# A change to a kernel

A Trainium2 kernel in raw Bass. Each change is traced through the code before it is run; then its result is given, and at the end why.

## The inputs

From the reference program:

~~~python
D_MODEL = 1024
BATCH = 1
SEQ = 256
DEPTH = 2
F32 = jnp.float32
EPS = 1e-6
NEG = -1e30
FORCE = 1e9
D_MIX = D_MODEL
D_LRU = D_MIX // 4
D_ATT = D_MIX // 2
D_CONV = D_MIX - D_LRU - D_ATT
LRU_BLOCKS = 4
LRU_BW = D_LRU // LRU_BLOCKS
LRU_CONV_W = 4
LRU_C = 8.0
HEAD_DIM = 64
N_HEADS = D_ATT // HEAD_DIM
N_KV = 2
GQA = N_HEADS // N_KV
KV_W = N_KV * HEAD_DIM
ROPE_THETA = 10000.0
CMP_LEN = 32
CMP_STRIDE = 16
CMP_HID = 256
SLC_LEN = 64
SLC_TOPN = 16
WINDOW = 512
Q_BLOCK = 128
CONV_K = 31
MOE_GROUPS = 4
MOE_EXPERTS = 4
MOE_TOPK = 2
MOE_HID = 512
IN_SIZES = [D_LRU, D_LRU, D_ATT, KV_W, KV_W, KV_W, KV_W, KV_W, KV_W, 3 * N_HEADS, 2 * D_CONV]
IN_COLS = sum(IN_SIZES)
kernel_name = 'hybrid_rglru_nsa_conformer_hmoe_adaln'
~~~

The reference program's inputs, by name, type and shape:

~~~text
x: float32 [1, 256, 1024]
c: float32 [1, 1024]
positions: int32 [1, 256]
ada_w: float32 [2, 1024, 6144]
ada_b: float32 [2, 6144]
norm1_g: float32 [2, 1024]
norm2_g: float32 [2, 1024]
w_in: float32 [2, 1024, 2328]
lru_conv_w: float32 [2, 4, 256]
lru_conv_b: float32 [2, 256]
lru_wa: float32 [2, 4, 64, 64]
lru_ba: float32 [2, 256]
lru_wx: float32 [2, 4, 64, 64]
lru_bx: float32 [2, 256]
lru_lambda: float32 [2, 256]
cmp_k_w1: float32 [2, 2048, 256]
cmp_k_w2: float32 [2, 256, 64]
cmp_v_w1: float32 [2, 2048, 256]
cmp_v_w2: float32 [2, 256, 64]
cmp_pos_k: float32 [2, 32, 64]
cmp_pos_v: float32 [2, 32, 64]
cnv_dw_w: float32 [2, 31, 256]
cnv_dw_b: float32 [2, 256]
cnv_ln_g: float32 [2, 256]
cnv_ln_b: float32 [2, 256]
out_norm_g: float32 [2, 1024]
w_out: float32 [2, 1024, 1024]
moe_rg_w: float32 [2, 1024, 4]
moe_rg_b: float32 [2, 4]
moe_re_w: float32 [2, 4, 1024, 4]
moe_re_b: float32 [2, 4, 4]
moe_w_gate: float32 [2, 4, 4, 1024, 512]
moe_w_up: float32 [2, 4, 4, 1024, 512]
moe_w_down: float32 [2, 4, 4, 512, 1024]
final_norm_g: float32 [1024]
~~~

## The kernel

This version passes the check below. Parts that the changes do not touch are left out, as marked.

~~~python
import numpy as np
import concourse.bass as bass
from concourse import mybir
from contextlib import ExitStack
P = 128
D = 1024
S = 256
TT = S // P
L = 2
KD = D // P
D_LRU, D_ATT, D_CONV = 256, 512, 256
HD, NH, NKV = 64, 8, 2
GQA = NH // NKV
CMP_LEN, CMP_STRIDE, CMP_HID = 32, 16, 256
NCMP = (S - CMP_LEN) // CMP_STRIDE + 1
LRU_W, CONV_K = 4, 31
NG, NE, FH = 4, 4, 512
EPS = 1e-6
NEG = -1e30
THETA = 10000.0
# ... lines 21 to 27 stand in the diff
def layout(fields):
    at, out = 0, {}
# ... lines 30 to 57 left out
    put("iota", np.tile(p + 1, (P, 1)))
# ... lines 59 to 85 left out
class Waits:
    def __init__(self):
        self.n, self.turn, self.per, self.start = {}, None, {}, {}
    def __call__(self, name, by=1):
        self.n[name] = self.n.get(name, 0) + by
        return self.now(name)
    def now(self, name):
        if self.turn is None:
            return self.n[name]
        return self.turn * self.per[name] + self.n[name]
    def loop(self, turn, per):
        self.turn, self.per, self.start = turn, per, dict(self.n)
    def end(self, turns):
        for name, n in self.n.items():
            if n != self.start.get(name, 0):
# ... lines 101 to 119 stand in the diff
def place(l, name):
# ... lines 121 to 127 stand in the diff
        def sb(name, shape, dt=f32):
            return ctx.enter_context(nc.sbuf_tensor(name, shape, dt))
        def sems(names, prefix=""):
            return {n: ctx.enter_context(nc.semaphore(prefix + n)) for n in names}
# ... lines 132 to 134 left out
        x = sb("x", [P, TT, D])
        xn = sb("xn", [P, TT, D])
        hT = sb("hT", [P, KD, S])
# ... lines 138 to 144 stand in the diff
        sc = sb("sc", [P, KD])
        stat = sb("stat", [P, 8])
# ... lines 147 to 153 left out
        vwin = sb("vwin", [P, TT, P + 3 * NH])
        gates = sb("gates", [P, TT, NH, 3])
# ... lines 156 to 164 stand in the diff
        mx = sb("mx", [P, NH, 4])
        sums = sb("sums", [P, TT, 3, NH])
        coef = sb("coef", [P, TT, 3, NH])
        cmx = sb("cmx", [P, NH])
        we = sb("we", [P, TT, NE])
        rt = sb("rt", [P, 256])
        flag = sb("flag", [1, 2], i32)
        sel = sb("sel", [P, TT, P])
        selT = sb("selT", [P, TT, P])
        wslot = sb("wslot", [P, NE])
        gcur = sb("gcur", [P, 8])
# ... lines 176 to 184 stand in the diff
        otmp = hT[:, 6:8, :].rearrange("p a b -> p (a b)")
        scmp = hT[:, 4, 0:NH * NCMP]
# ... lines 187 to 197 left out
        bank = [ctx.enter_context(nc.psum_tensor(f"bank{i}", [P, 512], f32)) for i in range(8)]
        opsum = bank[6:8]
        q = sems(SEMS + PASS_SEMS)
        second = [sems(PASS_SEMS, f"second{l}_") for l in range(L)]
        loaded = [ctx.enter_context(nc.semaphore(f"loaded{i}")) for i in range(NSLOT)]
        loaded2 = [[ctx.enter_context(nc.semaphore(f"second{l}_loaded{i}")) for i in range(3)] for l in range(L)]
        def C(name, rows=P):
            return const[:rows, CONST[name][0]:CONST[name][1]]
        def W(l, name):
            return param[l][:, PARAM[name][0]:PARAM[name][1]]
        def abank(k):
            return bank[(k - 1) % 3]
        def dbank(k):
            return bank[3 + (k - 1) % 3]
        ident, ones = C("ident"), C("ones")
# ... lines 213 to 216 left out
        def k3(ap, k):
            return ap.rearrange("p (k n) -> p k n", k=k)
# ... lines 219 to 225 stand in the diff
                return m[name], value
            return m[name], turn * TURNS[name] + (value - back * TURNS[name])
        @block.tensor
        def _(pe):
            n = Waits()
            mm = nc.tensor.matmul
# ... lines 232 to 239 left out
            def proj_tok(b, l, name, c0, width):
                w = k3(slot_of(l, name)[:, :], KD) if name != "win" else \
                    k3(slot_of(l, name)[:, 0:KD * (C_WIN[1] - C_WIN[0])], KD)
                for t in range(TT):
                    for k in range(KD):
                        last = mm(b[:, t * width:(t + 1) * width], hT[:, k, t * P:(t + 1) * P],
                                  w[:, k, c0:c0 + width], start=(k == 0), stop=(k == KD - 1))
                return last
# ... lines 248 to 265 stand in the diff
                for k in range(KD):
                    last = mm(b[:, k:k + 1], acc[:, (6 * l + part) % 3, k:D:KD], ones[:, 0:1], start=True, stop=True)
                last.then_inc(q["dve_full"], 1)
            def mod_row(part, l):
                pe.wait_ge(q["acc_ready"], n("acc_ready"))
                pe.wait_ge(q["bias_row"], n("bias_row", 16))
                for h in range(2):
                    b = act_job("row", l, part, h)
# ... lines 274 to 280 stand in the diff
                for j in range(KD // 2):
                    b = act_job("hT", l, norm, j) if j % 2 == 0 else dve_job("hT", l, norm, j)
# ... lines 283 to 286 left out
                    last.then_inc(q["act_full" if j % 2 == 0 else "dve_full"], 1)
# ... lines 288 to 293 left out
            def attention(l, t):
# ... lines 295 to 306 left out
                for i in range(NH + 3):
# ... lines 308 to 315 left out
                        nc.tensor.transpose(b[0:NH * NCMP, 0:P], scmp, ident).then_inc(q["act_full"], 1)
                    if 2 <= i < NH + 2:
                        h = i - 2
                        key = ("pT", (l * TT + t) * NH + h)
# ... lines 320 to 338 left out
                b = dve_job("ocmp", l, t)
# ... lines 340 to 417 stand in the diff
            mod_cols(0, 0)
            mod_cols(0, 1)
            for l in range(L):
                rows_to_hT(l, 0)
                arrived(l, "conv")
                for h in range(2):
                    last = proj_ch(act_job("conv", l, h), l, "conv", h * D_CONV, 2).then_inc(q["act_full"], 1)
# ... lines 425 to 546 left out
                last.then_inc(q["dve_full"], 1)
# ... lines 548 to 550 left out
                mm(b[:, 0:NG], C("tri"), oh[:, 0, :], start=True, stop=True)
                mm(b[:, NG:2 * NG], ones, oh[:, 0, :], start=True, stop=False)
# ... lines 553 to 573 stand in the diff
            A = nc.scalar.activation
            def step(ins):
                return ins.then_inc(q["act_steps"], 1)
            def own():
# ... lines 578 to 586 stand in the diff
            def row_roots():
# ... lines 588 to 591 left out
                A(stat[:, 2:4], stat[:, 0:2], ACT.Sqrt, bias=C("eps"), scale=1.0 / D).then_inc(q["norm_root"], 1)
            def rows_to_hT(norm):
                act.wait_ge(q["modcols"], n("modcols"))
                for j in (0, 2):
                    b = full()
                    for i in range(2):
                        k = 2 * j + i
# ... lines 599 to 632 stand in the diff
            A(sinT[:, :], arena[:, 0:S], ACT.Sin)
            A(cosT[:, :], arena[:, S:2 * S], ACT.Sin).then_inc(q["trig"], 1)
            act.wait_ge(q["lam_a"], n("lam_a"))
            A(ltmp[:, :, 2:4], ltmp[:, :, 0:2], ACT.Exp, scale=-1.0).then_inc(q["lam_e"], 1)
            act.wait_ge(q["lam_w"], n("lam_w"))
            A(ltmp[:, :, 8:10], ltmp[:, :, 4:6], ACT.Ln).then_inc(q["lam_ln"], 1)
            act.wait_ge(q["consts"], 16 * (1 + L))
# ... lines 640 to 646 stand in the diff
                b = full()
                A(cth, b[:, :], ACT.Tanh, scale=0.5).then_inc(q["act_free"], 1)
                evac(xlp[:, :, LRU_W - 1:])
                b = full()
                A(glg, b[:, :], ACT.Gelu_apprx_tanh).then_inc(q["act_free"], 1)
# ... lines 652 to 656 left out
                for i, dst in enumerate((thr, thi)):
                    b = full()
                    for ct in range(2):
                        last = A(dst[:, ct, :], b[:, ct * S:(ct + 1) * S], ACT.Tanh,
                                 bias=lamb[:, l, 2 + 2 * i + ct:3 + 2 * i + ct], scale=0.5)
# ... lines 662 to 665 left out
                for ct in range(2):
                    last = A(tv[:, ct, :], thr[:, ct, :], ACT.Tanh, bias=lamb[:, l, ct:ct + 1],
                             scale=lamb[:, l, ct:ct + 1])
# ... lines 669 to 677 left out
                A(crs, b[:, 0:S], ACT.Sqrt, bias=C("eps"), scale=1.0 / D_CONV).then_inc(q["act_free"], 1)
                b = full()
                A(lrs, b[:, 0:S], ACT.Sqrt, bias=C("eps"), scale=1.0 / D_LRU).then_inc(q["act_free"], 1)
# ... lines 681 to 683 left out
                for ct in range(2):
                    last = A(cacc[:, ct, :], cacc[:, ct, :], ACT.Silu, bias=W(l, "lnb")[:, ct:ct + 1],
                             scale=W(l, "lng")[:, ct:ct + 1])
# ... lines 687 to 692 stand in the diff
                      ACT.Gelu_apprx_tanh).then_inc(q["act_free"], 1)
                evac(kcmp[:, :], NKV * NCMP)
                evac(grow[:, 0:CH])
                evac(grow[:, CH:D])
                for t in range(TT):
                    w = (t + 1) * P
                    act.wait_ge(q["cmp_s"], n("cmp_s"))
                    A(scmp, scmp, ACT.Exp, scale=HD ** -0.5).then_inc(q["cmp_p"], 1)
# ... lines 701 to 715 left out
                for t in range(TT):
# ... lines 717 to 723 stand in the diff
                evac(grow[:, 0:CH])
                evac(grow[:, CH:D])
                act.wait_ge(q["lg_ready"], n("lg_ready"))
# ... lines 727 to 741 stand in the diff
            row_roots()
        @block.vector
        def _(vec):
            n = Waits()
            made = Waits()
            V = nc.vector
            def step(ins, name="dve_steps"):
                made(name)
                return ins.then_inc(q[name], 1)
            def own(name="dve_steps"):
                vec.wait_ge(q[name], made.now(name))
            def do(ins, name="dve_steps"):
                step(ins, name)
                own(name)
            def wait_drained(*key):
# ... lines 757 to 763 stand in the diff
                return V.tensor_scalar(out_, in_, s1, s2, op0, op1)
            def halves(ap):
                return ap.rearrange("p (a b) -> p a b", a=2)
            def modulation(part):
                for h in range(2):
                    name = "ada" + str(2 * part + h)
                    s, before = place(0, name)
                    vec.wait_ge(loaded[s], 16 * (before + 1))
                    w = k3(ring[s][:, :], KD)
                    dst = acc[:, part, h * CH:(h + 1) * CH]
# ... lines 774 to 832 left out
                        do(V.tensor_copy(pT[(i - 2) % 3][:, 0:2 * w], b[:, 0:2 * w]), "dve_free")
# ... lines 834 to 843 left out
                do(V.tensor_tensor(heads(oatt[t]), heads(b[:, :]), weight(0), ALU.mult), "dve_free")
# ... lines 845 to 850 left out
            gsel, own1 = rt[:, 58:60], rt[:, 158:160]
            def select_tokens():
                do(ts(gcur[:, 1:3], gsel, gcur[:, 0:1], None, ALU.is_equal))
                do(V.tensor_tensor(gcur[:, 3:5], gcur[:, 1:3], own1, ALU.mult))
# ... lines 855 to 897 stand in the diff
                for t in range(TT):
                    for h in range(2):
                        b = full()
                        dst = x[:, t, h * CH:(h + 1) * CH]
                        step(V.tensor_tensor(dst, b[:, :], dst, ALU.add), "dve_free")
                vec.wait_ge(m["dve_free"], made.now("dve_free"))
            def credits(m):
                vec.sem_inc(m["dve_free"], 3)
# ... lines 906 to 912 stand in the diff
            vec.wait_ge(q["consts"], 16 * (1 + L))
# ... lines 914 to 954 left out
            for l in range(L):
# ... lines 956 to 961 stand in the diff
                cw = W(l, "ccw").rearrange("p (a b) -> p a b", a=2)
                for j in range(CONV_K):
                    for ct in range(2):
                        if j:
                            vec.wait_ge(q["dve_steps"], made.now("dve_steps") - 1 + (j == CONV_K - 1 and ct))
# ... lines 967 to 1069 left out
                        do(V.tensor_tensor(ropa, b[:, :], grow[:, h * CH:(h + 1) * CH], ALU.mult), "dve_free")
# ... lines 1071 to 1126 left out
                do(V.memset(gcur[:, 0:1], 0.0))
                select_tokens()
# ... lines 1129 to 1134 stand in the diff
                    moe_pass(q, n, made, l, "loop")
                    n.end(NG)
                    made.end(NG)
                more = vec.value_load(flag[0:1, 0:1], min_val=0, max_val=1)
                with vec.If(more > 0):
                    m2, made2 = second[l], Waits()
                    credits(m2)
                    made2("dve_free", 3)
                    def do2(ins, name="dve_steps"):
                        ins.then_inc(m2[name], 1)
                        vec.wait_ge(m2[name], made2(name))
                    do2(V.tensor_copy(gcur[:, 0:1], rt[:, 169:170]))
                    do2(ts(own1, own1, -float(P), None, ALU.add))
                    do2(ts(gcur[:, 1:3], gsel, gcur[:, 0:1], None, ALU.is_equal))
                    do2(V.tensor_tensor(gcur[:, 3:5], gcur[:, 1:3], own1, ALU.mult))
# ... lines 1150 to 1156 stand in the diff
            do(V.reciprocal(stat[:, 4:6], stat[:, 2:4]))
            for t in range(TT):
# ... lines 1159 to 1161 left out
        def _(pool):
            made = Waits()
            made("acc_ready", 2)
            def do(ins, name="pool_steps"):
                ins.then_inc(q[name], 1)
                pool.wait_ge(q[name], made(name))
            def modulation(l, part, names, last_use):
                pool.wait_ge(*last_use)
                for h, (ring_l, name) in enumerate(names):
                    s, before = place(ring_l, name)
# ... lines 1172 to 1191 left out
                                   sem_at(q, written["cols", l, 3 + part]))
        @block.sync
        def _(sync):
# ... lines 1195 to 1225 left out
            first, rest = GROUP[:NSLOT], GROUP[NSLOT:]
            for l in range(L):
                head = HEADS[l]
                for i, name in enumerate(head):
                    if l == 0 and i < 2:
                        continue
# ... lines 1232 to 1257 stand in the diff
                            sync.wait_ge(*sem_at(second[l], used["second", l, GROUP[j - 3]]))
                        load_expert(l, name, g2, loaded2[l][j % 3])
                    for name in GROUP[-3:]:
                        sync.wait_ge(*sem_at(second[l], used["second", l, name]))
            for t in range(TT):
                sync.wait_ge(q["out_ready"], t + 1)
                sync.dma_start(out[0, t * P:(t + 1) * P, :], xn[:, t, :]).then_inc(q["stored"], 16)
# ... lines 1265 to 1324 left out
~~~

## The check

Each version is built for the chip and then run in the instruction-level simulator with its race detector on. The run must end, and the outputs must be finite and agree with the reference within bounds. A version can fail by a data race, a semaphore race, a deadlock, NaN or inf, wrong values, a read of memory that it has not written, or a refusal by the build. The simulator fills memory that was never written with NaN and refuses most reads of bytes that still belong to an earlier tile.

## Change 1, to the kernel above

~~~diff
--- before.py
+++ after.py
@@ -21,7 +21,9 @@
 LP = CMP_LEN * HD // P
 CH = 512
 SLOT = 4096
-NSLOT = 6
+NSLOT = 4
+QT = SLOT // 4
+NQ = 3
 NC6 = 6 * D
 IN_COLS = 2328
 C_CONV, C_LRU, C_Q, C_KV, C_WIN = (1816, 2328), (0, 512), (512, 1024), (1024, 1536), (1536, 1816)
@@ -101,19 +103,23 @@
                 assert n - self.start.get(name, 0) == self.per[name], (name, n - self.start.get(name, 0))
                 self.n[name] += (turns - 1) * self.per[name]
         self.turn = None
-PASS_SEMS = ("act_full", "act_free", "dve_full", "dve_free", "dve_steps", "sel_ready", "hidT_read", "ys_ready")
-TURNS = {"act_full": 1 + 2 * NE, "act_free": 1 + 2 * NE, "dve_full": 4 + NE + 4, "dve_free": 4 + NE + 4,
-         "dve_steps": 2 + 4 + 1, "sel_ready": 1, "hidT_read": NE, "ys_ready": 1}
+PASS_SEMS = ("act_full", "act_free", "dve_full", "dve_free", "dve_steps", "sel_ready", "ys_ready", "hi_ready",
+             "lo_ready", "split_free", "operand_hi", "xg_ready")
+TURNS = {"act_full": 2, "act_free": NE + 2, "dve_full": 2 + NE + 1 + 4, "dve_free": 2 + NE + NE + 1 + 4,
+         "dve_steps": 6, "sel_ready": 1, "ys_ready": 1, "hi_ready": 4 * 3 * NE, "lo_ready": 4 * 3 * NE,
+         "split_free": 4 * 3 * NE, "operand_hi": NE + 1, "xg_ready": 1}
+TURNS["act_jobs"], TURNS["dve_jobs"] = TURNS["act_free"], TURNS["dve_free"]
 SEMS = ("consts", "c_in", "x_in", "sc_ready", "bias_row", "acc_ready", "acc_read", "modcols", "norm_root", "xn_ready",
         "conv_sum", "conv_sq", "conv_sd", "conv_ln", "conv_silu", "conv_sq2", "lru_conv", "lru_at", "lru_q",
         "lru_root", "lru_sq", "rope_ready", "gate_th", "cmp_s", "cmp_p", "s_ready", "p_ready", "pT_read",
         "o_free", "att_ss", "att_root", "att_n", "y_ready", "lg_ready", "lg_exp", "top_d", "top_exp",
         "routed", "lam_a", "lam_e", "lam_w", "lam_ln", "angle", "trig", "x_done", "act_steps", "gain_in",
         "out_ready", "stored", "pool_steps")
-OWN = ("ada4", "conv", "lru", "q", "kv", "ada5", "win", "cmpk", "cmpv", "ada6", "ada7", "ada8", "ada9", "ada10",
+OWN = ("conv", "lru", "q", "ada4", "kv", "win", "ada5", "ada6", "cmpk", "cmpv", "ada7", "ada8", "ada9", "ada10",
        "ada11")
 HEADS = [(("ada0", "ada1", "ada2", "ada3") if l == 0 else ()) + OWN +
          (("next0", "next1", "out0", "out1", "next2", "next3") if l < L - 1 else ("out0", "out1")) for l in range(L)]
+GATHER = ((0, 1, 2), (3, 4, 5), (6, 7))
 GROUP = ("g0", "u0", "g1", "u1", "d0", "g2", "u2", "d1", "g3", "u3", "d2", "d3")
 BEFORE = [sum(len(HEADS[i]) + NG * len(GROUP) for i in range(l)) for l in range(L)]
 TURN = len(GROUP) // NSLOT
@@ -121,7 +127,7 @@
     c = BEFORE[l] + (HEADS[l].index(name) if name in HEADS[l] else len(HEADS[l]) + GROUP.index(name))
     return c % NSLOT, c // NSLOT
 def build(nc, d, out):
-    f32, i32 = mybir.dt.float32, mybir.dt.int32
+    f32, i32, f32r = mybir.dt.float32, mybir.dt.int32, mybir.dt.float32r
     ALU, ACT, X = mybir.AluOpType, mybir.ActivationFunctionType, mybir.AxisListType.X
     ctx = ExitStack()
     with ctx:
@@ -138,7 +144,6 @@
         yT = sb("yT", [P, KD, S])
         acc = sb("acc", [P, 3, D])
         grow = sb("grow", [P, D])
-        brow = sb("brow", [1, D])
         cols = sb("cols", [P, 4, KD])
         amul = sb("amul", [P, 2, KD])
         scin = sb("scin", [P, KD])
@@ -156,9 +161,13 @@
         hidc = sb("hidc", [P, 2, 2, NKV * NCMP])
         kcmp = sb("kcmp", [P, NKV * NCMP])
         vcmp = sb("vcmp", [NCMP, NKV, HD])
-        vblk = sb("vblk", [NH * NCMP, NH, HD])
         xlp = sb("xlp", [P, 2, LRU_W - 1 + S])
         vp = sb("vp", [P, 2, CONV_K - 1 + S])
+        vblk = vp[:, :, :].rearrange("p a b -> p (a b)")[0:NH * NCMP, 0:NH * HD].rearrange("p (h e) -> p h e", h=NH)
+        wh = [sb(f"wh{i}", [P, QT], f32r) for i in range(NQ)]
+        wl = [sb(f"wl{i}", [P, QT], f32r) for i in range(NQ)]
+        xgh, xgl = (sb(name, [P, KD, P], f32r) for name in ("xgh", "xgl"))
+        hidTh, hidTl = ([sb(f"{name}{i}", [P, FH], f32r) for i in range(2)] for name in ("hidTh", "hidTl"))
         cacc = sb("cacc", [P, 2, S])
         lamb = sb("lamb", [P, L, 6])
         ltmp = sb("ltmp", [P, L, 12])
@@ -176,9 +185,9 @@
         arena = sb("arena", [P, 3072])
         silu = [arena[:, 0:512], arena[:, 512:1024]]
         hid = [arena[:, 1024:1536], arena[:, 1536:2048]]
-        hidT = [arena[:, 2048:2560], arena[:, 2560:3072]]
+        xg = arena[:, 2048:3072].rearrange("p (k c) -> p k c", c=P)
         ys = raw[:, 0:4, :].rearrange("p a b -> p (a b)")
-        xg = yT[:, 0:4, :].rearrange("p a (b c) -> p (a b) c", c=P)
+        brow = {2: xn[0:1, 1, :], 5: arena[0:1, 2 * D:3 * D]}
         sp = [arena[:, 512 * i:512 * (i + 1)] for i in range(3)]
         pT = [arena[:, 1536 + 512 * i:2048 + 512 * i] for i in range(3)]
         oatt = [hT[:, 2 * t:2 * t + 2, :].rearrange("p a b -> p (a b)") for t in range(TT)]
@@ -219,7 +228,7 @@
         def slot_of(l, name):
             return ring[place(l, name)[0]]
         block = ctx.enter_context(nc.Block())
-        written, drained, used = {}, {}, {}
+        written, drained, used, bank_of = {}, {}, {}, {}
         def sem_at(m, mark, turn=None, back=0):
             name, value = mark
             if turn is None:
@@ -248,18 +257,22 @@
             def arrived(l, name):
                 s, before = place(l, name)
                 pe.wait_ge(loaded[s], 16 * (before + 1))
-            def act_job(*key):
-                pe.wait_ge(q["act_free"], n("act_free"))
-                k = n.n["act_free"]
-                written[key], drained[key] = ("act_full", k), ("act_free", k + 3)
-                return abank(k)
-            def dve_job(*key):
-                pe.wait_ge(q["dve_free"], n("dve_free"))
-                k = n.n["dve_free"]
-                written[key], drained[key] = ("dve_full", k), ("dve_free", k + 3)
-                return dbank(k)
-            def wait_drained(*key):
-                pe.wait_ge(*sem_at(q, drained[key]))
+            def job(which, key, m, n, signalled):
+                full, free = which + "_full", which + "_free"
+                pe.wait_ge(m[free], n(free))
+                if signalled:
+                    n(full)
+                    written[key] = full, n.n[full]
+                k = n.n[free]
+                drained[key] = free, k + 3
+                bank_of[key] = abank(k) if which == "act" else dbank(k)
+                return bank_of[key]
+            def act_job(*key, m=q, n=n, signalled=True):
+                return job("act", key, m, n, signalled)
+            def dve_job(*key, m=q, n=n, signalled=True):
+                return job("dve", key, m, n, signalled)
+            def wait_drained(*key, m=q, n=n):
+                pe.wait_ge(*sem_at(m, drained[key], n.turn))
             def mod_cols(l, part):
                 b = dve_job("cols", l, part)
                 pe.wait_ge(q["acc_ready"], n("acc_ready"))
@@ -274,7 +287,7 @@
                     last = mm(b[:, :], ones, acc[:, (6 * l + part) % 3, h * CH:(h + 1) * CH], start=True, stop=False)
                     if h:
                         last.then_inc(q["acc_read"], 1)
-                    last = mm(b[:, :], C("ones", 1), brow[0:1, h * CH:(h + 1) * CH], start=False, stop=True)
+                    last = mm(b[:, :], C("ones", 1), brow[part][:, h * CH:(h + 1) * CH], start=False, stop=True)
                     last.then_inc(q["act_full"], 1)
             def rows_to_hT(l, norm):
                 pe.wait_ge(q["xn_ready"], n("xn_ready"))
@@ -340,78 +353,84 @@
                 wait_drained("pcT", l, t)
                 mm(b[:, :], pcT[0:NH * NCMP, :], vblk[:, :, :].rearrange("p a b -> p (a b)"),
                    start=True, stop=True).then_inc(q["dve_full"], 1)
-            def moe_pass(m, n, l, kind, wait_chunk):
-                def act_job(*key):
-                    pe.wait_ge(m["act_free"], n("act_free"))
-                    k = n.n["act_free"]
-                    key = (kind, l) + key
-                    written[key], drained[key] = ("act_full", k), ("act_free", k + 3)
-                    return abank(k)
-                def dve_job(*key):
-                    pe.wait_ge(m["dve_free"], n("dve_free"))
-                    k = n.n["dve_free"]
-                    key = (kind, l) + key
-                    written[key], drained[key] = ("dve_full", k), ("dve_free", k + 3)
-                    return dbank(k)
-                def wait_drained(*key):
-                    pe.wait_ge(*sem_at(m, drained[(kind, l) + key], n.turn))
+            def gather(m, n, l, kind):
                 pe.wait_ge(m["sel_ready"], n("sel_ready"))
-                b = dve_job("weights")
-                for t in range(TT):
-                    last = mm(b[:, 0:NE], sel[:, t, :], we[:, t, :], start=(t == 0), stop=(t == TT - 1))
-                last.then_inc(m["dve_full"], 1)
-                b = dve_job("selT")
-                for t in range(TT):
-                    last = nc.tensor.transpose(b[:, t * P:(t + 1) * P], sel[:, t, :], ident)
-                last.then_inc(m["dve_full"], 1)
-                for ks in ((0, 1, 2, 3), (4, 5), (6, 7)):
-                    b = act_job("gather", 0) if ks[0] == 0 else dve_job("gather", ks[0])
+                for ks in GATHER:
+                    ring_of, name = (dve_job, "dve_full") if ks is GATHER[-1] else (act_job, "act_full")
+                    b = ring_of(kind, l, "gather", ks[0], m=m, n=n)
                     for i, k in enumerate(ks):
                         for t in range(TT):
                             last = mm(b[:, i * P:(i + 1) * P], xn[:, t, k:D:KD], sel[:, t, :],
                                       start=(t == 0), stop=(t == TT - 1))
-                    last.then_inc(m["act_full" if ks[0] == 0 else "dve_full"], 1)
-                wait_drained("gather", 0)
-                wait_drained("gather", 6)
-                def up(e):
-                    for c in "gu":
-                        b = act_job("g", e) if c == "g" else dve_job("u", e)
-                        wait_chunk(c + str(e))
-                        w = k3(slot_of(l, c + str(e))[:, :], KD)
-                        for k in range(KD):
-                            last = mm(b[:, :], xg[:, k, :], w[:, k, :], start=(k == 0), stop=(k == KD - 1))
-                        last.then_inc(m["act_full" if c == "g" else "dve_full"], 1)
-                        used[kind, l, c + str(e)] = written[kind, l, c, e]
-                def down(e):
-                    b = act_job("hidT", e)
-                    wait_drained("u", e)
+                    last.then_inc(m[name], 1)
+            def moe_pass(m, n, l, kind):
+                def adrain(*key, signalled=True):
+                    return act_job(kind, l, *key, m=m, n=n, signalled=signalled)
+                def vdrain(*key, signalled=True):
+                    return dve_job(kind, l, *key, m=m, n=n, signalled=signalled)
+                def selection():
+                    b = vdrain("weights")
+                    for t in range(TT):
+                        last = mm(b[:, 0:NE], sel[:, t, :], we[:, t, :], start=(t == 0), stop=(t == TT - 1))
+                    last.then_inc(m["dve_full"], 1)
+                    b = vdrain("selT")
+                    for t in range(TT):
+                        last = nc.tensor.transpose(b[:, t * P:(t + 1) * P], sel[:, t, :], ident)
+                    last.then_inc(m["dve_full"], 1)
+                def quarter(products):
+                    i = n.n.get("hi_ready", 0) % NQ
+                    pe.wait_ge(m["hi_ready"], n("hi_ready"))
+                    for w, part in ((wh[i], 0), (wh[i], 1), (wl[i], 0)):
+                        if w is wl[i]:
+                            pe.wait_ge(m["lo_ready"], n("lo_ready"))
+                        for dst, left, c, start, stop in products:
+                            last = mm(dst, left[part], w[:, c:c + CH], start=start and w is wh[i] and part == 0,
+                                      stop=stop and w is wl[i])
+                    last.then_inc(m["split_free"], 1)
+                    n("split_free")
+                def up(c, e):
+                    b = (adrain if c == "g" else vdrain)(c, e, signalled=False)
+                    for i in range(4):
+                        quarter([(b[:, :], (xgh[:, k, :], xgl[:, k, :]), (k % 2) * CH, k == 0, k == KD - 1)
+                                 for k in (2 * i, 2 * i + 1)])
+                    written[kind, l, c, e] = ("split_free", n.n["split_free"] + NQ)
+                def transpose(e):
+                    b = vdrain("hidT", e)
+                    wait_drained(kind, l, "u", e, m=m, n=n)
                     for j in range(FH // P):
                         last = nc.tensor.transpose(b[:, j * P:(j + 1) * P], hid[e % 2][:, j:FH:FH // P], ident)
-                    last.then_inc(m["act_full"], 1)
-                    wait_drained("hidT", e)
-                    wait_chunk("d" + str(e))
-                    w = k3(slot_of(l, "d" + str(e))[:, :], FH // P)
-                    for h in range(2):
-                        for j in range(FH // P):
-                            last = mm(opsum[h][:, :], hidT[e % 2][:, j * P:(j + 1) * P], w[:, j, h * CH:(h + 1) * CH],
-                                      start=(e == 0 and j == 0), stop=(e == NE - 1 and j == FH // P - 1))
-                    last.then_inc(m["hidT_read"], 1)
-                    hidT_reads[0] += 1
-                    used[kind, l, "d" + str(e)] = ("hidT_read", hidT_reads[0])
-                hidT_reads = [n.n.get("hidT_read", 0)]
-                up(0)
-                up(1)
+                    last.then_inc(m["dve_full"], 1)
+                def down(e):
+                    wait_drained(kind, l, "hidT", e, m=m, n=n)
+                    for j in range(FH // P):
+                        left = tuple(part[e % 2][:, j * P:(j + 1) * P] for part in (hidTh, hidTl))
+                        quarter([(opsum[h][:, :], left, h * CH, e == 0 and j == 0, e == NE - 1 and j == FH // P - 1)
+                                 for h in range(2)])
+                    written[kind, l, "d", e] = ("split_free", n.n["split_free"] + NQ)
+                pe.wait_ge(m["xg_ready"], n("xg_ready"))
+                up("g", 0)
+                selection()
+                up("u", 0)
+                up("g", 1)
+                transpose(0)
+                up("u", 1)
                 down(0)
-                up(2)
+                up("g", 2)
+                transpose(1)
+                up("u", 2)
                 down(1)
-                up(3)
+                up("g", 3)
+                transpose(2)
+                up("u", 3)
                 down(2)
+                transpose(3)
+                if kind == "loop":
+                    gather(m, n, l, kind)
                 down(3)
-                n.n["hidT_read"] = hidT_reads[0]
                 pe.wait_ge(m["ys_ready"], n("ys_ready"))
                 for t in range(TT):
                     for h in range(2):
-                        b = dve_job("scatter", t, h)
+                        b = vdrain("scatter", t, h)
                         mm(b[:, :], selT[:, t, :], ys[:, h * CH:(h + 1) * CH], start=True, stop=True)\
                             .then_inc(m["dve_full"], 1)
             pe.wait_ge(q["consts"], 16 * (1 + L))
@@ -553,21 +572,18 @@
                 mm(b[:, NG:2 * NG], C("tri"), oh[:, 1, :], start=False, stop=True)
                 mm(b[:, 2 * NG:3 * NG], ones, oh[:, 0, :], start=True, stop=False)
                 mm(b[:, 2 * NG:3 * NG], ones, oh[:, 1, :], start=False, stop=True).then_inc(q["dve_full"], 1)
-                def wait_chunk(name):
-                    s, before = place(l, name)
-                    pe.wait_ge(loaded[s], n.turn * (16 * TURN) + 16 * (before + 1))
+                gather(q, n, l, "first")
                 with pe.Fori(0, NG) as g:
                     n.loop(g, TURNS)
-                    moe_pass(q, n, l, "loop", wait_chunk)
+                    moe_pass(q, n, l, "loop")
                     n.end(NG)
-                n("sel_ready")
+                n("xg_ready")
                 pe.wait_ge(q["routed"], l + 1)
                 full = pe.value_load(flag[0:1, 0:1], min_val=0, max_val=1)
                 with pe.If(full > 0):
-                    def wait_chunk2(name):
-                        j = GROUP.index(name)
-                        pe.wait_ge(loaded2[l][j % 3], 16 * (j // 3 + 1))
-                    moe_pass(second[l], Waits(), l, "second", wait_chunk2)
+                    n2 = Waits()
+                    gather(second[l], n2, l, "second")
+                    moe_pass(second[l], n2, l, "second")
         @block.scalar
         def _(act):
             n = Waits()
@@ -578,9 +594,9 @@
                 act.wait_ge(q["act_steps"], n("act_steps"))
             def full():
                 act.wait_ge(q["act_full"], n("act_full"))
-                return abank(n.n["act_full"])
+                return abank(n("act_jobs"))
             def own_drain():
-                act.wait_ge(q["act_free"], n.n["act_full"] + 3)
+                act.wait_ge(q["act_free"], n.n["act_jobs"] + 3)
             def evac(dst, src_cols=512, rows=P):
                 b = full()
                 return A(dst, b[0:rows, 0:src_cols], ACT.Copy).then_inc(q["act_free"], 1)
@@ -599,34 +615,62 @@
                         last = A(hT[:, k, :], b[:, i * S:(i + 1) * S], ACT.Identity,
                                  bias=cols[:, 2 * norm, k:k + 1], scale=amul[:, norm, k:k + 1])
                     last.then_inc(q["act_free"], 1)
-            def moe_pass(m, n, l, kind):
-                def full():
+            def gather(m, n, l, kind, between=lambda: None):
+                for ks in GATHER[:-1]:
                     act.wait_ge(m["act_full"], n("act_full"))
-                    return abank(n.n["act_full"])
-                b = full()
-                for k in range(4):
-                    last = A(xg[:, k, :], b[:, k * P:(k + 1) * P], ACT.Identity,
-                             bias=cols[:, 2, k:k + 1], scale=amul[:, 1, k:k + 1])
-                last.then_inc(m["act_free"], 1)
+                    n("act_jobs")
+                    b = abank(n.n["act_jobs"])
+                    for i, k in enumerate(ks):
+                        last = A(xg[:, k, :], b[:, i * P:(i + 1) * P], ACT.Identity,
+                                 bias=cols[:, 2, k:k + 1], scale=amul[:, 1, k:k + 1])
+                    last.then_inc(m["act_free"], 1)
+                between()
+                act.wait_ge(*sem_at(m, drained[kind, l, "gather", 3], n.turn))
+                act.wait_ge(*sem_at(m, drained[kind, l, "gather", 6], n.turn))
+                A(xgh[:, :, :], xg, ACT.Copy).then_inc(m["operand_hi"], 1)
+            def moe_pass(m, n, l, kind, wait_chunk):
+                made = [0]
+                def split(quarters):
+                    for c in range(made[0], made[0] + quarters):
+                        name, i = GROUP[c // 4], c % 4
+                        if i == 0:
+                            wait_chunk(name)
+                        act.wait_ge(m["split_free"], n("split_free"))
+                        A(wh[c % NQ][:, :], slot_of(l, name)[:, i * QT:(i + 1) * QT], ACT.Copy)\
+                            .then_inc(m["hi_ready"], 1)
+                    made[0] += quarters
                 def gate(e):
                     if e >= 2 or kind == "loop":
                         act.wait_ge(*sem_at(m, drained[kind, l, "u", (e - 2) % NE], n.turn, int(e < 2)))
-                    b = full()
-                    A(silu[e % 2], b[:, :], ACT.Silu).then_inc(m["act_free"], 1)
+                    act.wait_ge(*sem_at(m, written[kind, l, "g", e], n.turn))
+                    n("act_jobs")
+                    A(silu[e % 2], bank_of[kind, l, "g", e][:, :], ACT.Silu).then_inc(m["act_free"], 1)
                 def hidden(e):
-                    b = full()
-                    A(hidT[e % 2], b[:, :], ACT.Copy).then_inc(m["act_free"], 1)
+                    act.wait_ge(*sem_at(m, written[kind, l, "hidT", e], n.turn))
+                    A(hidTh[e % 2][:, :], bank_of[kind, l, "hidT", e][:, :], ACT.Copy).then_inc(m["operand_hi"], 1)
+                split(7)
                 gate(0)
+                split(8)
                 gate(1)
                 hidden(0)
+                split(12)
                 gate(2)
                 hidden(1)
+                split(12)
                 gate(3)
                 hidden(2)
+                split(8)
                 hidden(3)
+                if kind == "loop":
+                    gather(m, n, l, kind, between=lambda: split(1))
+                else:
+                    split(1)
             def credits(m):
                 act.sem_inc(m["act_free"], 3)
+            def split_credits(m):
+                act.sem_inc(m["split_free"], NQ)
             credits(q)
+            split_credits(q)
             act.wait_ge(q["c_in"], 16)
             A(sc[:, :], scin[:, :], ACT.Silu).then_inc(q["sc_ready"], 1)
             act.wait_ge(q["angle"], n("angle"))
@@ -640,7 +684,6 @@
             for l in range(L):
                 if l:
                     act.wait_ge(q["x_done"], n("x_done"))
-                act.dma_start(brow[:, :], d["ada_b"][l:l + 1, 2 * D:3 * D]).then_inc(q["bias_row"], 16)
                 row_roots()
                 rows_to_hT(0)
                 evac(cu)
@@ -687,6 +730,8 @@
                 last.then_inc(q["conv_silu"], 1)
                 b = full()
                 A(crs2, b[:, 0:S], ACT.Sqrt, bias=C("eps"), scale=1.0 / D_CONV).then_inc(q["act_free"], 1)
+                act.wait_ge(q["y_ready"], 2 * l + 1)
+                act.dma_start(brow[2], d["ada_b"][l:l + 1, 2 * D:3 * D]).then_inc(q["bias_row"], 16)
                 for kv in range(2):
                     b = full()
                     A(hidc[:, kv, :, :], b[:, 0:64].rearrange("p (a b) -> p a b", a=2)[:, :, 0:NKV * NCMP],
@@ -717,7 +762,7 @@
                     act.wait_ge(q["att_ss"], n("att_ss"))
                     A(astat[:, t, 1:2], astat[:, t, 0:1], ACT.Sqrt, bias=C("eps"), scale=1.0 / D_ATT)\
                         .then_inc(q["att_root"], 1)
-                act.dma_start(brow[:, :], d["ada_b"][l:l + 1, 5 * D:6 * D]).then_inc(q["bias_row"], 16)
+                act.dma_start(brow[5], d["ada_b"][l:l + 1, 5 * D:6 * D]).then_inc(q["bias_row"], 16)
                 act.wait_ge(q["x_done"], n("x_done"))
                 row_roots()
                 rows_to_hT(1)
@@ -727,15 +772,25 @@
                 A(rt[:, 60:68], rt[:, 50:58], ACT.Exp).then_inc(q["lg_exp"], 1)
                 act.wait_ge(q["top_d"], n("top_d"))
                 A(rt[:, 142:144], rt[:, 140:142], ACT.Exp).then_inc(q["top_exp"], 1)
+                def wait_chunk(name):
+                    s, before = place(l, name)
+                    act.wait_ge(loaded[s], n.turn * (16 * TURN) + 16 * (before + 1))
+                def wait_chunk2(name):
+                    j = GROUP.index(name)
+                    act.wait_ge(loaded2[l][j % 3], 16 * (j // 3 + 1))
+                gather(q, n, l, "first")
                 with act.Fori(0, NG) as g:
                     n.loop(g, TURNS)
-                    moe_pass(q, n, l, "loop")
+                    moe_pass(q, n, l, "loop", wait_chunk)
                     n.end(NG)
                 act.wait_ge(q["routed"], l + 1)
                 more = act.value_load(flag[0:1, 0:1], min_val=0, max_val=1)
                 with act.If(more > 0):
+                    n2 = Waits()
                     credits(second[l])
-                    moe_pass(second[l], Waits(), l, "second")
+                    split_credits(second[l])
+                    gather(second[l], n2, l, "second")
+                    moe_pass(second[l], n2, l, "second", wait_chunk2)
             act.wait_ge(*sem_at(q, written["cols", L - 1, 4]))
             act.dma_start(acc[:, 1, :], d["final_norm_g"]).then_inc(q["gain_in"], 16)
             act.wait_ge(q["x_done"], n("x_done"))
@@ -757,7 +812,7 @@
                 vec.wait_ge(*sem_at(q, drained[key]))
             def full():
                 vec.wait_ge(q["dve_full"], n("dve_full"))
-                return dbank(n.n["dve_full"])
+                return dbank(n("dve_jobs"))
             def wait(name):
                 vec.wait_ge(q[name], n(name))
             def ts(out_, in_, s1, s2, op0, op1=ALU.bypass):
@@ -855,43 +910,86 @@
                 for t in range(TT):
                     do(ts(sel[:, t, :], C("iota"), gcur[:, 3 + t:4 + t], None, ALU.is_equal),
                        "sel_ready" if t == TT - 1 else "dve_steps")
-            def moe_pass(m, n, made, l, kind):
+            def maker(m, n, made):
+                def full():
+                    vec.wait_ge(m["dve_full"], n("dve_full"))
+                    n("dve_jobs")
+                    return dbank(n.n["dve_jobs"])
                 def step(ins, name="dve_steps"):
                     made(name)
                     return ins.then_inc(m[name], 1)
                 def do(ins, name="dve_steps"):
                     step(ins, name)
                     vec.wait_ge(m[name], made.now(name))
-                def full():
-                    vec.wait_ge(m["dve_full"], n("dve_full"))
-                    return dbank(n.n["dve_full"])
-                b = full()
-                step(V.tensor_copy(wslot[:, :], b[:, 0:NE]), "dve_free")
-                b = full()
-                step(V.tensor_copy(selT[:, :, :], b[:, 0:TT * P].rearrange("p (a b) -> p a b", a=2)), "dve_free")
-                for k0 in (4, 6):
-                    b = full()
-                    for i in range(2):
-                        k = k0 + i
-                        ins = ts(xg[:, k, :], b[:, i * P:(i + 1) * P], amul[:, 1, k:k + 1],
-                                 cols[:, 2, k:k + 1], ALU.mult, ALU.add)
-                        step(ins, "dve_free" if i else "dve_steps")
-                vec.wait_ge(m["dve_free"], made.now("dve_free"))
-                for e in range(NE):
+                return full, step, do
+            def gather(m, n, made, l, kind, between=lambda: None):
+                full, step, do = maker(m, n, made)
+                b = full()
+                for i, k in enumerate(GATHER[-1]):
+                    step(ts(xg[:, k, :], b[:, i * P:(i + 1) * P], amul[:, 1, k:k + 1], cols[:, 2, k:k + 1],
+                            ALU.mult, ALU.add), "dve_free" if i else "dve_steps")
+                between()
+                vec.wait_ge(m["operand_hi"], n("operand_hi"))
+                step(V.tensor_tensor(xgl[:, :, :], xg, xgh[:, :, :], ALU.subtract), "xg_ready")
+            def moe_pass(m, n, made, l, kind):
+                full, step, do = maker(m, n, made)
+                done = [0]
+                def rest(quarters):
+                    for c in range(done[0], done[0] + quarters):
+                        name, i = GROUP[c // 4], c % 4
+                        vec.wait_ge(m["hi_ready"], n("hi_ready"))
+                        step(V.tensor_tensor(wl[c % NQ][:, :], slot_of(l, name)[:, i * QT:(i + 1) * QT],
+                                             wh[c % NQ][:, :], ALU.subtract), "lo_ready")
+                        if i == 3:
+                            used[kind, l, name] = ("lo_ready", made.n["lo_ready"])
+                    done[0] += quarters
+                def hidden(e):
                     vec.wait_ge(*sem_at(m, drained[kind, l, "g", e], n.turn))
-                    b = full()
+                    vec.wait_ge(*sem_at(m, written[kind, l, "u", e], n.turn))
+                    n("dve_jobs")
+                    b = bank_of[kind, l, "u", e]
                     if e >= 2 or kind == "loop":
                         vec.wait_ge(*sem_at(m, written[kind, l, "hidT", (e - 2) % NE], n.turn, int(e < 2)))
                     step(V.scalar_tensor_tensor(hid[e % 2], b[:, :], wslot[:, e:e + 1], silu[e % 2],
                                                 ALU.mult, ALU.mult), "dve_free")
-                    if e == 1 and kind == "loop":
-                        do(ts(gcur[:, 0:1], gcur[:, 0:1], 1.0, None, ALU.add))
-                        do(ts(gcur[:, 1:3], gsel, gcur[:, 0:1], None, ALU.is_equal))
-                        do(V.tensor_tensor(gcur[:, 3:5], gcur[:, 1:3], own1, ALU.mult))
-                        for t in range(TT):
-                            step(ts(sel[:, t, :], C("iota"), gcur[:, 3 + t:4 + t], None, ALU.is_equal),
-                                 "sel_ready" if t == TT - 1 else "dve_steps")
-                vec.wait_ge(*sem_at(m, used[kind, l, "d" + str(NE - 1)], n.turn))
+                def hidden_rest(e):
+                    b = full()
+                    vec.wait_ge(m["operand_hi"], n("operand_hi"))
+                    step(V.tensor_tensor(hidTl[e % 2][:, :], b[:, :], hidTh[e % 2][:, :], ALU.subtract), "dve_free")
+                rest(7)
+                b = full()
+                step(V.tensor_copy(wslot[:, :], b[:, 0:NE]), "dve_free")
+                b = full()
+                step(V.tensor_copy(selT[:, :, :], b[:, 0:TT * P].rearrange("p (a b) -> p a b", a=2)), "dve_free")
+                vec.wait_ge(m["dve_free"], made.now("dve_free"))
+                rest(4)
+                hidden(0)
+                rest(4)
+                hidden_rest(0)
+                rest(4)
+                hidden(1)
+                if kind == "loop":
+                    do(ts(gcur[:, 0:1], gcur[:, 0:1], 1.0, None, ALU.add))
+                    do(ts(gcur[:, 1:3], gsel, gcur[:, 0:1], None, ALU.is_equal))
+                    do(V.tensor_tensor(gcur[:, 3:5], gcur[:, 1:3], own1, ALU.mult))
+                    for t in range(TT):
+                        step(ts(sel[:, t, :], C("iota"), gcur[:, 3 + t:4 + t], None, ALU.is_equal),
+                             "sel_ready" if t == TT - 1 else "dve_steps")
+                rest(8)
+                hidden_rest(1)
+                rest(4)
+                hidden(2)
+                rest(8)
+                hidden_rest(2)
+                rest(4)
+                hidden(3)
+                rest(4)
+                hidden_rest(3)
+                if kind == "loop":
+                    gather(m, n, made, l, kind, between=lambda: rest(1))
+                else:
+                    rest(1)
+                vec.wait_ge(*sem_at(m, written[kind, l, "d", NE - 1], n.turn))
                 for h in range(2):
                     step(V.tensor_tensor(ys[:, h * CH:(h + 1) * CH], opsum[h][:, :],
                                          grow[:, h * CH:(h + 1) * CH], ALU.mult), "ys_ready" if h else "dve_steps")
@@ -906,7 +1004,6 @@
             credits(q)
             made("dve_free", 3)
             step(V.memset(xlp[:, :, 0:LRU_W - 1], 0.0))
-            step(V.memset(vp[:, :, 0:CONV_K - 1], 0.0))
             wait("sc_ready")
             modulation(0)
             vec.wait_ge(q["x_in"], 32)
@@ -956,6 +1053,7 @@
                 if l:
                     normalize_rows()
                 rows_to_hT(0)
+                do(V.memset(vp[:, :, 0:CONV_K - 1], 0.0))
                 wait_drained("conv", l, 1)
                 do(ts(csq, cth, 0.5, 0.5, ALU.mult, ALU.add))
                 do(V.tensor_tensor(vp[:, :, CONV_K - 1:], cu, csq, ALU.mult))
@@ -1129,6 +1227,7 @@
                 wait_drained("row", l, 5, 1)
                 if l < L - 1:
                     gain_cols(l + 1, 0, "n1g")
+                gather(q, n, made, l, "first")
                 with vec.Fori(0, NG) as g:
                     n.loop(g, TURNS)
                     made.loop(g, TURNS)
@@ -1150,7 +1249,9 @@
                     for t in range(TT):
                         do2(ts(sel[:, t, :], C("iota"), gcur[:, 3 + t:4 + t], None, ALU.is_equal),
                             "sel_ready" if t == TT - 1 else "dve_steps")
-                    moe_pass(m2, Waits(), made2, l, "second")
+                    n2 = Waits()
+                    gather(m2, n2, made2, l, "second")
+                    moe_pass(m2, n2, made2, l, "second")
                 do(V.memset(gcur[:, 0:1], 0.0), "x_done")
             wait("norm_root")
             vec.wait_ge(q["gain_in"], 16)
@@ -1232,26 +1333,26 @@
                     if i >= NSLOT:
                         sync.wait_ge(*sem_at(q, used["head", l, head[i - NSLOT]]))
                     elif l:
-                        sync.wait_ge(*sem_at(q, used["loop", l - 1, rest[i]], NG - 1))
+                        sync.wait_ge(*sem_at(q, used["loop", l - 1, GROUP[i - NSLOT]], NG - 1))
                     load(l, name)
                 for i, name in enumerate(first):
                     sync.wait_ge(*sem_at(q, used["head", l, head[i - NSLOT]]))
                     load_expert(l, name, 0, loaded[place(l, name)[0]])
                 with sync.Fori(0, NG - 1) as g:
-                    for name, last in zip(rest, first):
+                    for name, last in zip(rest, GROUP):
                         sync.wait_ge(*sem_at(q, used["loop", l, last], g))
                         load_expert(l, name, g, loaded[place(l, name)[0]])
-                    for name, last in zip(first, rest):
+                    for name, last in zip(first, GROUP[-NSLOT:]):
                         sync.wait_ge(*sem_at(q, used["loop", l, last], g))
                         load_expert(l, name, g + 1, loaded[place(l, name)[0]])
-                for name, last in zip(rest, first):
+                for name, last in zip(rest, GROUP):
                     sync.wait_ge(*sem_at(q, used["loop", l, last], NG - 1))
                     load_expert(l, name, NG - 1, loaded[place(l, name)[0]])
                 sync.wait_ge(q["routed"], l + 1)
                 full = sync.value_load(flag[0:1, 0:1], min_val=0, max_val=1)
                 with sync.If(full > 0):
                     g2 = sync.value_load(flag[0:1, 1:2], min_val=0, max_val=NG - 1)
-                    for name in rest:
+                    for name in GROUP[-NSLOT:]:
                         sync.wait_ge(*sem_at(q, used["loop", l, name], NG - 1))
                     for j, name in enumerate(GROUP):
                         if j >= 3:
~~~

### Trace

1. The hunks in order.
 - Constants: NSLOT 6→4, QT=1024, NQ=3.
 - `PASS_SEMS` and `TURNS` are rewritten, OWN is reordered, GATHER is added; `place` is now mod 4.
 - Buffers: `brow` aliases xn and arena; `vblk` aliases vp; f32r tiles wh/wl, xgh/xgl, hidTh/hidTl are new; xg moves to arena 2048:3072.
 - PE: one `job` helper, separate full/free counts, `gather` moved to the end of the previous turn, three-product quarters.
 - ACT: splits weights high, gates, copies hidT high. DVE: writes the low parts and hidden.
 - ACT also moves the `brow[2]` DMA; the `brow[5]` one keeps its place. DVE moves the vp memset into the layer loop.
 - Sync: load and reuse pairs for four slots.

2. Per-turn counts, since `end` asserts them.
 - PE act_free: 4 g + 2 gathers = 6 = NE+2. act_full: 2.
 - PE dve_free: 2 + 4 u + 4 hidT + 1 + 4 = 15. dve_full omits u: 11. Both match TURNS.
 - Quarters: 8 chunks × 4 + 4 × 4 = 48.
 - ACT splits 7+8+12+12+8+1 = 48. DVE rests 7+4+4+4+8+4+8+4+4+1 = 48.
 - DVE dve_steps: 1 (gather k=6) + 3 + 1 (sel) + 1 (ys) = 6. operand_hi: 4+1 = 5. xg_ready, sel_ready and ys_ready: 1 each.
 All asserts hold. 6, 15 and 48 are multiples of 3, so Python bank and quarter indices stay fixed over turns.

3. Job order against drain order. PE's DVE-ring order is weights, selT, u0, hidT0, u1, hidT1, u2, hidT2, u3, hidT3, gather 6, scatter ×4. DVE drains exactly so. The ACT ring is g0..g3, gather 0, gather 3 on both sides. Hence `drained = k + 3` names the right drain.

4. Can the split pipeline deadlock? ACT quarter c waits split_free ≥ c+1, so quarter c-3 is freed.
 - Start: ACT 0-6 needs quarter 3 freed; DVE `rest(7)` supplies lo 0-6; PE finishes g0 (0-3). `selection()` needs two DVE banks, free after the old scatters.
 - DVE drains weights and selT, then lo 7-10. hi 10 needs 7 freed, and u0 (4-7) is finishable. `hidden(0)` needs gate 0, issued by ACT before hi 7.
 - PE g1 needs lo 11, after `hidden(0)`, which needs only u0 and gate 0. transpose(0) needs u0 drained.
 - Middle: ACT 15-26 needs quarter 23, the end of g2. g2 needs down(0) 16-19, which needs hidT0 drained. `hidden_rest(0)` precedes lo 15. DVE `hidden(1)` after lo 18 needs u1 (12-15) and gate 1, issued before hi 15. DVE `rest(8)` to 26 needs only 23 freed, ahead of transpose(1). Closed.
 - Next: 27-38 needs 35 (end of g3); lo 27-30, `hidden(2)`, lo 31-38 follow the same pattern.
 - End: ACT to 46 needs 43 (down 2), whose lo 43 follows `hidden(3)`, needing u3 (36-39) and gate 3. PE transposes 3, gathers, then down(3) 44-47. ACT issues 47 in `between`, after draining gathers 0 and 3, which PE issues before down(3); DVE's lo 47 follows its gather drain. No cycle.

5. Reuse of split buffers. wh[c%3] is guarded by split_free. wl is written after `hi_ready`, which follows that wait, so quarter c-3 was consumed. The increment rides on the quarter's last matmul, and the Trainium skill's TensorE page states that matmuls start and complete in program order. Closed.

6. hidTh[e%2]: ACT writes it after hidT(e) was written, and PE issued down(e-2) before that transpose, across turns also (down(2) and down(3) precede transpose(0)/(1)). ACT and DVE both read the hidT bank. Do they collide? DVE waits `operand_hi` before its subtract, so the reads are serial.

7. xg, xgh, xgl. ACT waits drained gather 3 (its own) and gather 6 (DVE) before `A(xgh...)`; DVE waits operand_hi before subtracting, so its own xg writes are covered too. The rewrite of xg next turn follows PE work that waited `xg_ready`. xgh is rewritten after PE's gather, issued behind up(u,3). Closed.

8. sel is overwritten near `hidden(1)`. Its readers, selection and the earlier gather, are finished because selT was drained. The last turn gathers with an empty selection; PE's extra `n("xg_ready")` accounts for it, and sel_ready balances at five per layer. Before the second pass rewrites sel, DVE has drained that gather.

9. Second pass: fresh credits of 3 could let ACT overwrite wh[0] while the loop's down(3) reads it. But `gather(second)` comes first on ACT and needs PE's act_full, issued after down(3) and the scatters. Closed. silu, hid and PSUM banks follow the same path.

10. Arithmetic of a quarter. `start` is true only for the first product with wh and part 0; `stop` only with wl. For gate/up, quarter i holds k=2i, 2i+1 at columns (k%2)*512; for down, quarter j holds 1024 columns, h*512. Products hi·hi, hi·lo and lo·hi make nearly an fp32 product. Both matmul operands are f32r, 512 output columns fill one bank, and every f32r tile is written by ACT or DVE under that dtype.

11. Slots. Head of layer 0 is 25 long, TURN=3, 12%4=0. rest[j] waits GROUP[j], and first waits GROUP[-4:]. `used` is now lo_ready after quarter 3; ACT's read precedes its hi_ready, so both readers are done. The second pass waits j-3, stricter than slot reuse j-4. Head order: cmpk waits kv, cmpv waits win, ada9 waits cmpk, ada10 waits cmpv, out0 waits ada10, g0 waits out0. ada10 needs acc[2] read by row 2, which ACT drains after kcmp, so after cmpk and cmpv; both are loaded by then. No loop seen.

12. brow[5] sits in arena 2048:3072, formerly pT[1] and pT[2]. The DMA follows the att_ss wait of the last t, so attention's reads are finished. xg is written there only after ACT evacuates both row halves. Where `ropa` lies is left out. brow[2] sits in xn row 0, after `y_ready >= 2l+1`; who uses xn as scratch, and where DVE signals y_ready, is left out. The placed wait covers a conv or LRU scratch.

13. vblk on vp: the conv pad is zeroed again each layer after rows_to_hT, with a `do` wait. Off-diagonal zeros of vblk must be rewritten every layer; its writer is left out. The initial region printed holds memsets of xlp and vp only. Head blocks begin at 15h, which does not suit partition-sliced writes, so a full masked write is plausible.

14. Space: removed 32768 + 4096 + 2048 = 38912 bytes; added 24576 + 8192 + 8192 = 40960. Growth is 2048 bytes per partition; the total cannot be formed.

15. No printed line gives a fault. The riskiest new access is the wh/wl ring shared by three engines, closed by `act.wait_ge(m["split_free"], n("split_free"))` with hi_ready passed to DVE. The residual risks are the unseen vblk writer, the xn/arena aliases and the 2 KiB growth. The forecast is that the version passes.

Verdict before the run: it passes the check (chance of passing: 80 in 100).

### Result

The version passed the check.

## Why change 1 passed

A near version failed with a data race:

~~~text
RaceCondition: Single-core race (core 0)
READ(xgl) without proper synchronization with prior op WRITE(xgl) which is DVE instruction #1006, but this READ is only synchronized with DVE instructions through #1005.
Prior Instruction I-6817 : DVE TensorTensor wait:S[operand_hi]>=22 out=[dt.float32r@xgl_set:[[1024, 128], [1, 1024]]] in=[dt.float32@arena_set+2048:[[3072, 128], [1, 1024]], dt.float32r@xgh_set:[[1024, 128], [1, 1024]]] op=AluOpType.subtract  update:S[xg_ready]++1
[cut]
~~~

From that version to this one:

~~~diff
--- before.py
+++ after.py
@@ -410,6 +410,6 @@
                 pe.wait_ge(m["xg_ready"], n("xg_ready"))
                 up("g", 0)
+                selection()
                 up("u", 0)
-                selection()
                 up("g", 1)
                 transpose(0)
@@ -578,4 +578,5 @@
                     moe_pass(q, n, l, "loop")
                     n.end(NG)
+                n("xg_ready")
                 pe.wait_ge(q["routed"], l + 1)
                 full = pe.value_load(flag[0:1, 0:1], min_val=0, max_val=1)
@@ -956,5 +957,5 @@
                     vec.wait_ge(m["operand_hi"], n("operand_hi"))
                     step(V.tensor_tensor(hidTl[e % 2][:, :], b[:, :], hidTh[e % 2][:, :], ALU.subtract), "dve_free")
-                rest(11)
+                rest(7)
                 b = full()
                 step(V.tensor_copy(wslot[:, :], b[:, 0:NE]), "dve_free")
@@ -962,4 +963,5 @@
                 step(V.tensor_copy(selT[:, :, :], b[:, 0:TT * P].rearrange("p (a b) -> p a b", a=2)), "dve_free")
                 vec.wait_ge(m["dve_free"], made.now("dve_free"))
+                rest(4)
                 hidden(0)
                 rest(4)
~~~

The easiest break is the count of `xg_ready` between layers. In each layer DVE's `gather` signals it once for "first" and once in each of the NG = 4 loop turns: 5 increments. PE's `moe_pass` waits once per turn: 4 waits. The fifth increment comes from the gather at the end of the last turn, which no loop turn uses. PE's `n("xg_ready")` after `n.end(NG)` counts it without waiting, so layer 1's first turn waits for 6, the value raised by its own "first" gather.

The near version lacks that line. Layer 1 would wait for 5, already met by layer 0's last gather, and PE could read `xgl` while DVE writes it. The message fits: `operand_hi` rises once for "first" and NE + 1 = 5 times per turn, so 1 + 4·5 = 21 in layer 0, and the named write, waiting for `operand_hi` >= 22, is layer 1's "first" subtract. The read is synchronized only through #1005, while the write is #1006. The part of the message shown does not name the reading instruction; a gate matmul on `xgl` is likely.

The deciding rule comes from the code's counts and the message: a wait that is to cover a producer must not ask for a value that an earlier increment already meets. The second pass has its own semaphores and starts from fresh counts.

The trace in hindsight. The forecast was right. Step 8 decided it: "PE's extra `n("xg_ready")` accounts for it". It gave no values for this: 5 increments against 4 waits per layer, so layer 1 needs 6. Step 7 closed `xgl` through `xg_ready` without carrying the count into layer 1.

Recounting gives 48 quarters, 15 and 11 on the DVE ring, 6 on the ACT ring, a 25-entry head, and 2048 bytes of growth.

Steps 12 and 13 rested on left-out lines (the users of `xn`, where `ropa` lies, the writer of `vblk`), and step 13 guessed at the write. Step 14 could form no total. The pass settles these for the build and simulator; a run on the chip is not run.

To carry over. When a gather is moved to the end of a loop turn to feed the next one, count its signals and its consumer's waits over the whole loop, and carry the unused last signal into the first wait of the next layer.
